# Windowed attention and gated linear recurrence with normalised input and output projections

A Trainium2 kernel in Tile, and a series of changes to it. Each change is traced through the code, then its result is given.

The kernel handles 2048 prompt tokens and 64 sample tokens in four superblocks. Each superblock's rows are normalised, transposed and split into high and low parts `xh` and `xl`, and `project` multiplies them with split weight tiles in three matmul passes per output range. Evacuation threads on the scalar and vector engines feed `attention` and `recurrence`, whose results go through `mixd` to an output projection built from the seven product matrices `wod`. A host-side `Plan` runs generators as threads and decides, with tokens and modelled times, the order in which instructions are written. Tile then gives out the slots and places the semaphores that order the engines.

## The inputs

The reference program's inputs, by name, type and shape:

~~~text
x_prompt: float32 [1, 2048, 1024]
x_sample: float32 [1, 64, 1024]
cache_attn_k: float32 [1, 1, 512, 8, 64]
cache_attn_v: float32 [1, 1, 512, 8, 64]
state_hgrn: float32 [1, 1, 4, 128, 128]
ln_in_g: float32 [1, 1024]
w_in: float32 [1, 1024, 4096]
rel_bias: float32 [1, 8, 257]
lb_gamma: float32 [2, 512]
hg_norm_g: float32 [1, 4, 128]
w_out: float32 [1, 1024, 1024]
ln_f_g: float32 [1024]
~~~

## The kernel

This version passes the check below. Parts that the changes do not touch are left out, as marked.

~~~python
from contextlib import ExitStack
import concourse.bass as bass
import concourse.tile as tile
from concourse import mybir
from concourse.masks import make_identity
from concourse._compat import with_exitstack
F32 = mybir.dt.float32
F32R = mybir.dt.float32r
U32 = mybir.dt.uint32
AF = mybir.ActivationFunctionType
ALU = mybir.AluOpType
ENG = mybir.EngineType
PSUM = bass.MemoryType.PSUM
DRAM = bass.MemoryType.DRAM
P = 128
D = 1024
KT = D // P
SEQ = 2048
DEC = 64
WIN = 512
NPAIR = 4
NHB = 4
EPS = 1e-6
WBUFS = 4
RAWB = 2
XNB = 3
PRB = 4
VTB = 3
BIG = 1e30
NEVER = 1e30
QUEUE = 800.0
SUPER = [
    (0, 512, [(0, 512)], [(0, 256), (256, 256)]),
    (512, 576, [(0, 256), (256, 320)], [(0, 256), (256, 320)]),
    (1024, 512, [(0, 512)], [(0, 256), (256, 256)]),
    (1536, 512, [(0, 512)], [(0, 256), (256, 256)]),
]
NMAX = 576
JOBS = [[(k, g) for g in range(4) for k in ("hf", "hq", "hi", "hg", "pg", "pq", "pk", "pv")] for _ in SUPER]
JOBS[-1][-12:] = [("hf", 3), ("hq", 3), ("pq", 2), ("pk", 2), ("pv", 2), ("hi", 3), ("hg", 3), ("pg", 2), ("pg", 3),
                  ("pq", 3), ("pk", 3), ("pv", 3)]
class Plan:
    def __init__(self):
        self.now = 0.0
        self.free = {"A": 0.0, "D": 0.0, "P": 0.0, "S": 0.0}
        self.threads = []
        self.count = 0
        self.stuck = 0
    def spawn(self, gen, prio=1):
        self.count += 1
        th = [prio, self.count, gen, None]
        self.threads.append(th)
        self.threads.sort(key=lambda t: t[:2])
        return th
    def _ready(self, want):
        if want is None:
            return True
        if callable(want):
            return want()
        return self._when(want) <= self.now
    def _when(self, want):
        if isinstance(want, tuple):
            return max(want[1], self.free[want[0]] - QUEUE)
        if isinstance(want, Tok):
            return want.when()
        return want
    def pump(self):
        moved = True
        any_ = False
        while moved:
            moved = False
            for th in list(self.threads):
                while self._ready(th[3]):
                    moved = any_ = True
                    try:
                        th[3] = next(th[2])
                        if th[3] is None:
                            th[3] = self.now + 1.0
                    except StopIteration:
                        self.threads.remove(th)
                        break
                if moved:
                    break
        return any_
    def skip(self):
        times = [self._when(th[3]) for th in self.threads if th[3] is not None and not callable(th[3])]
        times = [t for t in times if t < NEVER]
        self.stuck = 0 if times else self.stuck + 1
        assert self.stuck < 1000, "no thread can go on"
        self.now = max(self.now, min(times)) if times else self.now + 100.0
    def main(self, gen):
        for want in gen:
            self.pump()
            while not self._ready(want):
                if not self.pump() and not self._ready(want):
                    if not callable(want):
                        times = [self._when(th[3]) for th in self.threads if th[3] is not None and not callable(th[3])]
                        self.now = min(times + [self._when(want)])
                    else:
                        self.skip()
    def drain(self):
        while self.threads:
            if not self.pump():
                self.skip()
    def mm(self, n, slow=False):
        self.now += 10.0 + 1.66 * n if slow else 12.0 + n / 2.37
    def pe(self):
        return self.now + 400.0
    def _on(self, e, ns, t):
        start = max(self.now, self.free[e], t)
        self.free[e] = start + ns
        return start + ns + 150.0
    def act(self, n, t=0.0):
        return self._on("A", 150.0 + 0.87 * n, t)
    def dve(self, n, t=0.0):
        return self._on("D", 150.0 + 1.05 * n, t)
    def pool(self, n, t=0.0):
        return self._on("P", 300.0 + 1.6 * n, t)
    def dma(self, kbytes, t=0.0):
        start = max(self.now, self.free["S"], t)
        self.free["S"] = start + kbytes * 2.8
        return self.free["S"] + 3500.0
class Tok:
    def __init__(self, plan, n):
        self.plan = plan
        self.at = [0.0] * n
    @property
    def n(self):
        return sum(t <= self.plan.now for t in self.at)
    def when(self):
        return min(self.at) if self.at else NEVER
    def take(self):
        self.at.remove(min(self.at))
    def get(self):
        while not self.n:
            yield self
        self.take()
    def put(self, k=1, t=0.0):
        self.at += [t] * k
# ... lines 140 to 163 left out
):
# ... lines 165 to 172 left out
    cst = ctx.enter_context(tc.tile_pool(name="cst", bufs=1))
    wk = ctx.enter_context(tc.tile_pool(name="wk", bufs=2))
    dr = ctx.enter_context(tc.tile_pool(name="dr", bufs=1, space=DRAM))
    ps = ctx.enter_context(tc.tile_pool(name="ps", bufs=2, space=PSUM))
    C = Plan()
    uid = [0]
    def T(pool_, shape, dt, tag, **kw):
        uid[0] += 1
        return pool_.tile(list(shape), dt, tag=tag, name=f"{tag}_{uid[0]}", **kw)
    def psum(tag, shape=(P, 512), bufs=1):
        return T(ps, shape, F32, tag, bufs=bufs)
    def acc_ps():
        return psum("acc", bufs=2)
    def s_ps():
        return psum("s", (P, 2, 512))
    def tr_ps():
        return psum("tr", bufs=2)
    def f32(ap):
        return ap.bitcast(F32)
    def f32r(ap):
        return ap.bitcast(F32R)
    def mm(out, w, x, n, slow=False, **kw):
        pe.matmul(out, w, x, **kw)
        C.mm(n, slow)
    def transpose(out, x, idn):
        pe.transpose(out, x, idn)
        C.now += 110.0
    tk = {k: Tok(C, n) for k, n in dict(acc=2, s_ps=1, tr=2, pv=1, g=1, pr=PRB, ph=2, sig=2, vT=VTB, mixa=2,
                                     w=WBUFS, raw=RAWB, xn=XNB, kv=1, q=1, rec=1, sga=2, bias=1, gf=1, gi=1, gg=1,
                                     ck=1, slot=4, x4=0, x5=0).items()}
    ident = T(cst, [P, P], F32, "ident")
    make_identity(nc, ident)
    ones = T(cst, [P, P], F32R, "ones")
    mask = T(cst, [P, P], U32, "mask")
    eps_t = T(cst, [P, 1], F32, "eps")
    one_t = T(cst, [P, 1], F32, "one")
    reset = T(cst, [P, 512], F32, "reset")
    asb = T(cst, [P, 4, P], F32, "asb")
    g_norm = T(cst, [P, NHB], F32, "gnorm")
    lb = T(cst, [P, NHB], F32, "lb")
    oml = T(cst, [P, NHB], F32, "oml")
    lbg = T(cst, [P, 2, NHB], F32, "lbg")
    st_p = [None] * NHB
    have = set()
    def constants():
        pool.memset(eps_t, EPS)
        pool.memset(one_t, 1.0)
        maskf = asb[:, 0]
        pool.memset(maskf, 1.0)
        dve.tensor_copy(ones, maskf)
        pool.affine_select(out=maskf, in_=maskf, pattern=[[1, P]], compare_op=ALU.is_ge, fill=0.0,
                           base=0, channel_multiplier=-1)
        dve.tensor_copy(mask, maskf)
        pool.memset(reset, 1.0)
        pool.memset(reset.rearrange("p (b t) -> p b t", t=32)[:, :, 0:1], 0.0)
        pool.memset(asb, 0.0)
    def forget_bounds():
        yield lambda: x_there.get((0, 1, 1), (0, 0))[0] == 4
        lmx = T(cst, [P, NHB], F32, "lmx")
        le = T(cst, [P, 2, NHB], F32, "le")
        dve.tensor_tensor(lmx, lbg[:, 0], lbg[:, 1], ALU.max)
        for i in range(2):
            dve.tensor_sub(le[:, i], lbg[:, i], lmx)
        t = C.dve(300)
        yield "A", t
        act.activation(le, le, AF.Exp)
        t = C.act(8, t)
        yield "D", t
        dve.tensor_add(lmx, le[:, 0], le[:, 1])
        dve.reciprocal(lmx, lmx)
        dve.tensor_mul(lb, le[:, 0], lmx)
        dve.tensor_scalar(oml, lb, -1.0, 1.0, ALU.mult, ALU.add)
        C.dve(400, t)
        have.add("bounds")
    mixd = [T(dr, [8, P, b[1]], F32, f"mixd{i}") for i, b in enumerate(SUPER)]
    carry = [[T(dr, [P, 4, 512], F32, f"carry{s}_{p}") for p in range(NPAIR)] for s in range(len(SUPER) - 1)]
    biasd = [T(dr, [P, 2, 640], F32, f"biasd{p}") for p in range(NPAIR)]
    wd = [T(dr, [P, 2, KT, P], F32, f"wd{nt}") for nt in range(32)]
    wod = [T(dr, [P, 2, 4, 512], F32, f"wod{i}") for i in range(7)]
    pa = ctx.enter_context(tc.tile_pool(name="pa", bufs=1))
    px = ctx.enter_context(tc.tile_pool(name="px", bufs=1))
    stkG = ExitStack()
    pg = stkG.enter_context(tc.tile_pool(name="pg", bufs=1, side="right"))
    g_in = T(px, [P, D], F32, "gin")
    xh = T(px, [P, KT, NMAX], F32R, "xh")
    xl = T(px, [P, KT, NMAX], F32R, "xl")
    def w_pair():
        return T(px, [P, 2, KT, P], F32R, "w", bufs=WBUFS)
    def raw_tile():
        return T(px, [P, KT, P], F32, "wraw", bufs=RAWB)
    def rstd_of(ss, rows, n):
        r = T(wk, [P, 1], F32, "rstd", bufs=4)
        act.activation(r[:rows], ss[:rows], AF.Ln, bias=eps_t[:rows], scale=1.0 / n)
        act.activation(r[:rows], r[:rows], AF.Exp, scale=-0.5)
        return r
    def x_rows(sb, c, rows):
        if c < WIN:
            tok = SUPER[sb][0] + c
            return x_prompt[tok : tok + rows, :]
        return x_sample[:rows, :]
    x_there = {}
    x_left = {(-1, 0): True, (-1, 1): True}
    def x_tile(sb, half, c, here=None, gain=None):
        off, bn = SUPER[sb][3][half]
        rows = min(P, off + bn - c)
        if here is None:
            yield from tk["xn"].get()
            xn = T(px, [P, D], F32, "xn", bufs=XNB)
            sp.dma_start(xn[:rows], x_rows(sb, c, rows))
            t = C.dma(512)
        else:
            xn, t = here
        if half and not sb:
            yield lambda: x_there.get((0, 0, 0), (0, 0))[0] == 4
        yield "A", t
        yield from tk["ck"].get()
        junk = T(wk, [P, D], mybir.dt.bfloat16, "ck", bufs=1)
        ss = T(wk, [P, 1], F32, "ss", bufs=4)
        act.activation(junk[:rows], xn[:rows], AF.Square, accum_out=ss[:rows])
        r = rstd_of(ss, rows, D)
        tk["ck"].put()
        t = C.act(1700, t)
        if not sb:
            yield lambda: "gain" in have and (not half or x_there.get((0, 0, 1), (0, 0))[0] == 4)
        yield "D", t
        g = g_in[:rows] if gain is None else gain
        dve.scalar_tensor_tensor(xn[:rows], xn[:rows], r[:rows], g, ALU.mult, ALU.mult)
        t = C.dve(1070, t)
        yield lambda: x_left.get((sb - 1, half), False)
        yield t
        ends = []
        for k0 in (0, 4):
            tags = ("g", "tr") if sb else ("acc", "tr", "g", "pv")
            while not any(tk[x].n for x in tags):
                some = [tk[x].when() for x in tags]
                yield min(some) if min(some) < NEVER else C.now + 150.0
            tag = [x for x in tags if tk[x].n][0]
            tk[tag].take()
            pt = psum(tag, bufs={"g": 1, "pv": 1}.get(tag, 2))
            for kt in range(k0, k0 + 4):
                transpose(pt[:, (kt - k0) * P : (kt - k0) * P + rows], xn[:rows, kt * P : (kt + 1) * P],
                          ident[:rows, :rows])
            ends.append((k0, tag, pt, C.pe()))
            if k0 and here is None:
                tk["xn"].put(1, C.pe())
            C.spawn(x_split(sb, half, c, rows, *ends[-1]), 0 if sb or half else -1)
    def x_split(sb, half, c, rows, k0, tag, pt, t):
        yield "A", t
        src = pt.rearrange("p (j t) -> p j t", t=P)[:, :, :rows]
        dh = xh[:, k0 : k0 + 4, c : c + rows]
        dl = xl[:, k0 : k0 + 4, c : c + rows]
        act.copy(dh, src)
        t = C.act(512, t)
        there(sb, half, 0, t)
        yield "D", t
        dve.tensor_sub(dl, src, f32(dh))
        t = C.dve(512, t)
        tk[tag].put(1, t)
        there(sb, half, 1, t)
    def there(sb, half, part, t):
        n, last = x_there.get((sb, half, part), (0, 0.0))
        x_there[sb, half, part] = (n + 1, max(last, t))
    def x_ready(sb, half, part):
        tiles = (SUPER[sb][3][half][1] + P - 1) // P
        n, t = x_there.get((sb, half, part), (0, 0.0))
        return n == 2 * tiles and t <= C.now
# ... lines 339 to 344 left out
    def weights():
        for j, (sb, nt) in enumerate(order):
# ... lines 347 to 356 left out
            else:
                yield from tk["raw"].get()
                raw = raw_tile()
                sp.dma_start(raw, w_in[nt].rearrange("p (k n) -> p k n", k=KT))
                t, tok = C.dma(512), "raw"
            C.spawn(w_split(j, nt, raw, t, tok), 2)
    def w_split(j, nt, raw, t, tok):
        yield "P", t
        yield lambda: j == 0 or j - 1 in w_at
        yield from tk["w"].get()
        w = w_pair()
        if j == 0:
            pool.tensor_copy(w[:, 0], raw)
            t = C.pool(700, t)
        else:
            dve.tensor_copy(w[:, 0], raw)
            t = C.dve(540, t)
        th = t
        yield "P", t
        for k in range(0, KT, 2):
            pool.tensor_sub(w[:, 1, k : k + 2], raw[:, k : k + 2], f32(w[:, 0, k : k + 2]))
            t = C.pool(320, t)
            if k == 0:
                w_at[j] = (w, th, t + 2500.0)
            if k < KT - 2:
                yield "P", t - 300.0
        if tok:
            tk[tok].put()
        yield t
        sp.dma_start(wd[nt], f32(w))
        C.dma(1024)
    def out_weights():
        for a in range(4):
            for tag in ("raw", "raw", "xn", "xn"):
                yield from tk[tag].get()
            r0, r1 = (raw_tile().rearrange("p k n -> p (k n)") for _ in range(2))
            stage = [T(px, [P, D], F32, "xn", bufs=XNB) for _ in range(2)]
            sp.dma_start(r0, w_out[a * P : (a + 1) * P, :])
            sp.dma_start(r1, w_out[(a + 4) * P : (a + 5) * P, :])
            yield "A", C.dma(1024)
            b11, b12, b21, b22 = r0[:, :512], r0[:, 512:], r1[:, :512], r1[:, 512:]
            state = dict(n=0, t=C.now)
            cols = [slice(c, c + 256) for c in (0, 256)]
            def split(i, src):
                st = stage[state["n"] % 2]
                t = max(state["t"], state.get(state["n"] - 2, 0.0))
                state["n"] += 1
                for c in cols:
                    yield "A", t
                    act.copy(f32r(st[:, c]), src[:, c])
                    t = C.act(256, t)
                    yield "P", t
                    pool.tensor_sub(f32r(st[:, c.start + 512 : c.stop + 512]), src[:, c], st[:, c])
                    t = C.pool(320, t)
                sp.dma_start(wod[i][:, :, a], st.rearrange("p (h c) -> p h c", h=2))
                state["t"] = t
                state[state["n"] - 1] = C.dma(512, t) + 2000.0
            def minus(out, x, y):
                for c in cols:
                    yield "P", state["t"]
                    pool.tensor_sub(out[:, c], x[:, c], y[:, c])
                    state["t"] = C.pool(320, state["t"])
            yield from split(0, b11)
            yield from split(1, b21)
            yield from split(5, b22)
            yield from tk["ck"].get()
            t3 = T(wk, [P, 512], F32, "ck", bufs=1)
            yield from minus(t3, b22, b12)
            yield from split(4, t3)
            tk["ck"].put(1, state["t"])
            yield from minus(b12, b12, b11)
            yield from minus(b22, b22, b12)
            yield from minus(b21, b21, b22)
            for i, src in ((3, b12), (2, b22), (6, b21)):
                yield from split(i, src)
            for tag, n in (("raw", 2), ("xn", 2)):
                tk[tag].put(n, C.now + 4000.0)
            yield C.now + 6000.0
    def project(j, ranges, evac, close=True, ready=None):
        yield lambda: j in w_at
        w, th, tl = w_at[j]
        yield th
        if ready:
            yield lambda: ready(0)
        for off, bn in ranges:
            yield from tk["acc"].get()
            acc = acc_ps()
            n = 0
            for i, (wi, x) in enumerate(((0, xh), (0, xl), (1, xh))):
                if ready and i == 1:
                    yield lambda: ready(1)
                if i == 2:
                    yield tl
                for kt in range(KT):
                    mm(acc[:, :bn], w[:, wi, kt, :], x[:, kt, off : off + bn], bn,
                       start=(kt == 0 and i == 0), stop=(kt == KT - 1 and i == 2))
                    n += 1
                    if n % 2 == 0:
                        yield None
            C.spawn(evac(acc[:, :bn], off, bn, C.pe()), 0)
        if close:
            tk["w"].put(1, C.pe())
    def silu_to(dst, tok=None):
        def ev(acc, off, bn, t):
            if tok:
                yield lambda: tok()
            yield from tk["sig"].get()
            yield "A", t
            sig = T(wk, [P, 512], F32, "sig", bufs=2)
            act.activation(sig[:, :bn], acc, AF.Exp, scale=-1.0)
            act.activation(sig[:, :bn], sig[:, :bn], AF.Ln, bias=one_t)
            act.activation(sig[:, :bn], sig[:, :bn], AF.Exp, scale=-1.0)
            t = C.act(3.4 * bn, t)
            yield "D", t
            dve.tensor_mul(dst()[:, off : off + bn], acc, sig[:, :bn])
            t = C.dve(bn, t)
            tk["sig"].put(1, t)
            tk["acc"].put(1, t)
        return ev
    own = (slice(0, 64), slice(64, 128))
    QW = 704
    ql = T(pa, [P, 2, QW], F32R, "ql")
    def split_k(src, kd, c0, n, t):
        c = slice(c0, c0 + n)
        for h in range(2):
            act.copy(kd[own[h], h, c], src[own[h]])
            t = C.act(n, t)
            yield "D", t
            dve.tensor_sub(kd[own[1 - h], h, c], src[own[h]], f32(kd[own[h], h, c]))
            t = C.dve(n, t)
            if h == 0:
                yield "A", t - 300.0
    def split_v(src, v, t0, nt, rows, t):
        s4 = src.rearrange("p t (h d) -> p t h d", h=2)
        dh = v[:rows, t0 : t0 + nt, 0::3, :]
        act.copy(dh, s4)
        t = C.act(nt * P, t)
        yield "D", t
        dve.tensor_sub(v[:rows, t0 : t0 + nt, 1:3, :], s4, f32(dh))
        return C.dve(nt * P, t)
    def rows_out(src, out, row, nt, cols, t):
        rows = src.shape[0]
        s4 = src.rearrange("p (a t j) -> p t a j", a=4, t=nt)
        for i in range(nt):
            sp.dma_start(out[row + i * P : row + i * P + rows, cols].rearrange("p (a j) -> p a j", a=4), s4[:, i])
        return C.dma(nt * rows)
    def split_rows(src, v, t0, nt, rows, t):
        s = src.rearrange("p (h a t j) -> p h a t j", h=2, a=2, t=nt)
        hi = v[:rows, t0 : t0 + nt, 0::3, :].rearrange("p t h (a j) -> p h a t j", a=2)
        lo = v[:rows, t0 : t0 + nt, 1:3, :].rearrange("p t h (a j) -> p h a t j", a=2)
        for h in range(2):
            act.copy(hi[:, h], s[:, h])
        t = C.act(nt * P + 150, t)
        yield "D", t
        for h in range(2):
            dve.tensor_sub(lo[:, h], s[:, h], f32(hi[:, h]))
        return C.dve(nt * P + 60, t)
    def turn_blocks(dst, src, bn):
        full = bn // P * P
        if full:
            dve.transpose(dst[:, :full].rearrange("p (b t j) -> p t b j", b=4, j=32),
                          src[:, :full].rearrange("p (t b j) -> p t b j", b=4, j=32))
        if bn > full:
            dve.transpose(dst[:, full:bn], src[:, full:bn])
        return C.dve(bn + 60)
    def turn_rows(tile_, bn, t):
# ... lines 523 to 528 left out
        for c, n, nb in parts:
            uid[0] += 1
            room = dr.tile([nb * 32, 4, n // nb], F32, tag=f"way{uid[0]}", name=f"way{uid[0]}")
# ... lines 532 to 543 left out
    def turn_windows():
        sp.dma_start(wind, bass.AP(rel_rev.tensor, P - 1, [[383, 2 * NPAIR], [-1, P], [1, 256]]))
        C.dma(1024)
# ... lines 547 to 682 left out
        def sg():
            if d.sg is None:
                d.sg = T(pa, [P, NMAX], F32, "sga", bufs=2)
            return d.sg
        def sga_free():
            if d.sg is None and d.sg_t is None:
                if tk["sga"].n == 0:
                    return False
                tk["sga"].take()
                d.sg_t = True
            return True
        C.spawn(open_(), 1)
        gate = silu_to(sg, sga_free)
        def ev_g(acc, off, bn, t):
            yield from gate(acc, off, bn, t)
            d.sg_n += bn
# ... lines 699 to 728 left out
    def softmax_exp(s, nm, nk, out, t):
        sm = T(wk, [P, 1], F32, "sm", bufs=4)
        act.activation(s[:, :nk], s[:, :nk], AF.Exp, bias=nm[:, 0:1], scale=-1.0, accum_out=sm)
        t = C.act(nk + 300, t)
        yield "D", t
        dve.reciprocal(sm, sm)
        dve.tensor_scalar(s[:, :nk], s[:, :nk], sm, None, ALU.mult)
        t = C.dve(0.55 * nk + 150, t)
        out.append((s, t))
    def vcols(v, t, h, rows):
        return v[:rows, t, 2 * h : 2 * h + 2, :].rearrange("p s d -> p (s d)")
    def split_p(pt, ph, krows, wid, t):
        act.copy(ph[:krows, 0, :wid], pt[:krows, :wid])
        t = C.act(wid, t)
        yield "D", t
        dve.tensor_sub(ph[:krows, 1, :wid], pt[:krows, :wid], f32(ph[:krows, 0, :wid]))
        return C.dve(wid, t)
    turn = dict(given=0, tr=0, ph=0)
    def p_group(g, done, free_pr, me):
# ... lines 748 to 770 left out
        done.append((ph, t))
    def finish_pv(h, pv, mix, qn, t):
        hs, ls = own[h], own[1 - h]
        act.copy(mix[hs, :qn], pv[ls, 0, :qn])
        t = C.act(qn, t)
        yield "D", t
        for i in range(2):
            dve.tensor_add(mix[hs, :qn], mix[hs, :qn], pv[hs, i, :qn])
            t = C.dve(qn, t)
        return t
# ... lines 781 to 786 left out
        def piece(kt, b):
            pr = prs[b][0][0]
            nk = min(5, b0 + b + 1) * P
            first = b0 + b + 1 - nk // P
            return (pr, (kt - first) * P, b * P)
# ... lines 792 to 985 left out
    def head_jobs(sb, h):
# ... lines 987 to 991 left out
        def front():
            if r.front is None:
                if tk["gf"].n == 0:
                    return False
                tk["gf"].take()
                r.front = True
                r.qs = T(pg, [P, NMAX], F32, "gq")
                r.kk = T(pg, [P, NMAX], F32, "gk")
                r.bc = T(pg, [P, NMAX], F32, "gb")
            return True
# ... lines 1002 to 1045 left out
        def ifree():
            if r.gi is None:
                if tk["gi"].n == 0:
                    return False
                tk["gi"].take()
                r.gi = True
                r.iv = T(pg, [P, 5 * P], F32, "gi")
            return True
        def qd():
            return r.qs
        r.gg = None
        def gfree():
            if r.gg is None:
                if tk["gg"].n == 0:
                    return False
                tk["gg"].take()
                r.gg = True
                r.sg = T(pg, [P, NMAX], F32, "gg")
            return True
        def sgd():
            return r.sg
        def counted(ev, name):
            def run(acc, off, bn, t):
                yield from ev(acc, off, bn, t)
                setattr(r, name, getattr(r, name) + bn)
                r.t = max(r.t, C.now + 900.0)
            return run
        return r, dict(f=ev_f, q=counted(silu_to(qd, front), "q_n"), i=ev_i, g=counted(silu_to(sgd, gfree), "g_n"))
    def recurrence(r):
        sb, h = r.sb, r.h
        t0, n, blocks = SUPER[sb][:3]
        for bi, (off, bn) in enumerate(blocks):
            lastb = bi == len(blocks) - 1
            yield lambda: r.f_n >= off + bn and r.q_n >= off + bn
            yield r.t
            yield from tk["rec"].get()
            yield from rec_block(r, off, bn, lastb)
            tk["rec"].put()
        tk["gi"].put()
    def rec_block(r, off, bn, lastb):
        sb, h = r.sb, r.h
        t0, n = SUPER[sb][:2]
        qs, kk, bc = r.qs, r.kk, r.bc
        nb = bn // 32
        c = slice(off, off + bn)
        b3 = bc[:, c].rearrange("p (b t) -> p b t", t=32)
        def tmp(tag, dt=F32):
            return T(pg, [P, 512], dt, tag)
        def v3(t):
            return t[:, :bn].rearrange("p (b t) -> p b t", t=32)
# ... lines 1096 to 1127 left out
        E = v3(eb)[:, :, 31]
# ... lines 1129 to 1147 left out
            pool.tensor_copy(fq[:, :nprc, 1], E4[:, :, 2])
            pool.tensor_copy(fk[:, :nprc, 0], E4[:, :, 1])
        if bn % P:
            b = 4 * nprc
            pool.tensor_copy(pf[:, b + 1 : b + 2], E[:, b : b + 1])
            pool.tensor_copy(sf[:, b : b + 1], E[:, b + 1 : b + 2])
            tm(et[:, nprc : nprc + 1], E[:, b : b + 1], E[:, b + 1 : b + 2], ALU.mult)
        tp = C.pool(1200)
        yield td
        A = asb
        def bank():
            return psum("g").rearrange("p (c t) -> p c t", t=P)
        def merged():
            if nprc:
                yield slice(0, nprc), P
            if bn % P:
                yield slice(nprc, nprc + 1), DEC
        q2 = T(pg, [P, 4, 2, 32], F32, "q2")
        k2 = T(pg, [P, 4, 2, 32], F32, "k2")
        yield "D", tp
        if nprc:
# ... lines 1169 to 1222 left out
        S = None if t0 + off == 0 else st_p[h]
        outs = []
        for i, (cc, nbk, smp) in enumerate(chunks):
# ... lines 1226 to 1244 left out
            S = new
# ... lines 1246 to 1297 left out
    NPROD = 7
    ADDS = [[(0, 0)], [(0, 0)], [], [(0, 1), (1, 1)], [], [(0, 1)], [(1, 0)]]
# ... lines 1300 to 1310 left out
    def ready_rows(sb):
        n = SUPER[sb][1]
        return done_a.get(sb, 0) >= NPAIR * n and all(done_g.get((sb, h), 0) >= n for h in range(NHB))
    def residual():
        rooms = (("xn",), ("bias",), ("x4", "pr", "pr"), ("x5", "sga"))
        def free(tags):
            return (all(tk[t].n for t in tags) and (tags[0] == "xn" or "scores" in have)
                    and (tags[0] != "x4" or tk["pr"].n > 2))
# ... lines 1319 to 1326 left out
        if tags[0] == "x5":
            return more[0](), T(pa, [P, NMAX], F32, "sga", bufs=2)[:, :512], tags, None
        x = T(px, [P, D], F32, "xn", bufs=XNB) if tags[0] == "xn" else last_bias()
        return x[:, :512], x[:, 512:], tags, x
    def last_bias():
        return T(wk, [P, 2, 640], F32, "bias", bufs=1).rearrange("p a c -> p (a c)")[:, :D]
    def load_residual(res, src, rows):
        l, r, _, x = res
        if x is not None:
            sp.dma_start(x[:rows], src)
        else:
            sp.dma_start(l[:rows], src[:, :512])
            sp.dma_start(r[:rows], src[:, 512:])
        return C.dma(512 * rows / P)
    def out_load(i):
# ... lines 1342 to 1344 left out
        if i % 2 == 0:
            for tok in (c, c + P):
                yield from tk["raw"].get()
                mr = raw_tile()
                sp.dma_start(mr, mixd[sb][:, :, tok : tok + P].rearrange("f p t -> p f t"))
                C.dma(512)
                blocks += [mr[:, 0:4], mr[:, 4:8]]
            tags = dict(raw=2)
        else:
            yield lambda: "projected" in have
            for n, tag in enumerate(("sig", "sig", "vT", "vT")):
                yield from tk[tag].get()
                m = T(wk, [P, 512], F32, tag, bufs=VTB if tag == "vT" else 2).rearrange("p (k t) -> p k t", t=P)
                f, tok = 4 * (n % 2), c + P * (n // 2)
                sp.dma_start(m, mixd[sb][f : f + 4, :, tok : tok + P].rearrange("f p t -> p f t"))
                C.dma(256)
                blocks.append(m)
            tags = dict(sig=2, vT=2)
        t = C.now + 2500.0
        if i % 2 == 0:
            yield from tk["sga"].get()
            extra = T(pa, [P, NMAX], F32, "sga", bufs=2)[:, :512]
            tags["sga"] = 1
        else:
            yield from tk["vT"].get()
            extra = T(wk, [P, 512], F32, "vT", bufs=VTB)
            tags["vT"] = 3
        extra = extra.rearrange("p (k t) -> p k t", t=P)
        rows_at[i] = (blocks, extra, tags, max(t, C.free["S"] + 2000.0))
        o = outp[i] = dict(res=[], t=[], left=[[2, 3], [2, 2]], b0={}, first=set(), u=0, used=False, rows=P)
        o["y"] = [y_prompt[SUPER[sb][0] + c + k * P : SUPER[sb][0] + c + (k + 1) * P, :] for k in range(2)]
        for k in range(2):
            r = yield from residual()
            tok = c + k * P
            o["t"].append(load_residual(r, x_rows(sb, tok, P), P))
            o["res"].append(r)
    def out_parts(slot):
        used = set()
        for i, k in steps:
# ... lines 1384 to 1386 left out
            if i not in used:
                used.add(i)
                if i == 3:
                    C.spawn(sample_load(), 2)
                if 2 <= i + 1 < len(pairs):
                    C.spawn(out_load(i + 1), 2)
            yield lambda: i in rows_at
            (a11, a12, a21, a22), s2, tags, t = rows_at[i]
# ... lines 1395 to 1398 left out
            m = slot()
            src = (a11, a12, s2, a21, a11, a12, a22)[k]
            yield "A", t
            act.copy(m[0], src)
            t = C.act(512, t)
            C.spawn(out_low(i, k, m, src, t, tags), 0.5)
    def out_low(i, k, m, src, t, tags):
        e = "P" if i < 2 and k != 3 else "D"
        for c in (slice(0, 2), slice(2, 4)) if e == "P" else (slice(0, 4),):
# ... lines 1408 to 1429 left out
    def sample_load():
        yield lambda: ready_rows(1) and ready_rows(len(SUPER) - 1)
        yield from tk["pr"].get()
        mr = T(wk, [P, 640], F32, "pr", bufs=PRB)[:, : 8 * DEC].rearrange("p (k t) -> p k t", t=DEC)
        sp.dma_start(mr, mixd[1][:, :, WIN : WIN + DEC].rearrange("f p t -> p f t"))
        rows_at["s"] = (mr, C.dma(256))
        r = yield from residual()
        tx = load_residual(r, x_rows(1, WIN, DEC), DEC)
        outp["s"] = dict(res=[r], t=[tx], left=[[2, 2]], b0={}, first=set(), rows=DEC, y=[y_sample])
# ... lines 1439 to 1465 left out
    def out_step(i, k):
# ... lines 1467 to 1475 left out
        for kt in range(4):
            for a, b in ((0, 0), (1, 0), (0, 1)):
                mm(bank[1], m[a][:, kt], w(b, kt), 512, start=n == 0, stop=n == 11)
                n += 1
                if n % 2 == 0:
                    yield None
        tk["slot"].put(1, C.pe())
        C.spawn(out_adds(i, k, bank, C.pe()), 0)
    def out_add(o, tile_, half, part, t, e="D"):
        yield lambda: len(o["res"]) > tile_
        t = max(t, o["t"][tile_])
        x = o["res"][tile_][half]
        if e == "D":
# ... lines 1489 to 1493 left out
                yield "P", t
                pool.tensor_add(x[:, c], x[:, c], part[:, c])
                t = C.pool(320, t)
        o["left"][tile_][half] -= 1
        if o["left"][tile_][half] == 0:
            C.spawn(out_norm(o, tile_, half, t), 0)
        return t
    def out_adds(i, k, bank, t):
        o = outp[i]
        u = reset if i % 2 else asb.rearrange("p c t -> p (c t)")
        if k == 0:
            yield lambda: i < 2 or outp[i - 2]["u"] == 4
            yield "A", t
            act.copy(u, bank[1])
            o["u"] = 1
            C.act(512, t)
        elif k in (2, 4):
            yield lambda: o["u"] == k // 2
            yield "D", t
            if k == 4:
                yield lambda: o["used"]
            dve.tensor_add(u, u, bank[1])
            t = C.dve(512, t)
            o["u"] = 1 + k // 2
        for tile_, half in ADDS[k]:
            t = yield from out_add(o, tile_, half, bank[1], t)
        tk[bank[0]].put(1, t)
        if k == 2:
            yield from out_add(o, 0, 1, u, t, "P")
            o["used"] = True
        if k == 4:
            for tile_, half in ((1, 1), (1, 0)):
                t = yield from out_add(o, tile_, half, u, t, "P")
            o["u"] = 4
# ... lines 1528 to 1610 left out
    def program():
# ... lines 1612 to 1618 left out
        wr0 = [raw_tile(), raw_tile(), kroom[:, D : 2 * D].rearrange("p (k n) -> p k n", k=KT),
               vroom[:, :D].rearrange("p (k n) -> p k n", k=KT)]
        for tag, n in (("raw", 2), ("xn", 3), ("kv", 1)):
            for _ in range(n):
                tk[tag].take()
        landed = {}
        C.now = 900.0
        for what, i in (("x", 0), ("x", 1), ("w", 0), ("x", 2), ("w", 1), ("x", 3), ("w", 2), ("w", 3)):
            if what == "x":
                sp.dma_start(xr0[i], x_rows(0, i * P, P))
            else:
                sp.dma_start(wr0[i], w_in[order[i][1]].rearrange("p (k n) -> p k n", k=KT))
            landed[what, i] = C.dma(640) - 1800.0
        turn_windows()
        for i in range(4):
            raws[i] = (wr0[i], landed["w", i], "raw" if i < 2 else None)
        spin = psum("g")
        gps = s_ps()
        tk["g"].take()
        tk["s_ps"].take()
        C.now = 1400.0
        C._on("P", 4000.0, 0.0)
        def first_x():
            for c in range(4):
                C.spawn(x_tile(0, c // 2, c * P, (xr0[c], landed["x", c]),
                               gps.rearrange("p a c -> p (a c)")), 0)
            yield lambda: x_there.get((0, 1, 1), (0, 0))[0] == 4
            tk["xn"].put(3, C.now)
            yield "A", C.now
            act.copy(g_in, gps.rearrange("p a c -> p (a c)"))
            tk["s_ps"].put(1, C.act(1024))
            for a in (f32(ql[64:128, 0]), f32(ql[0:64, 1])):
                yield "P", 0.0
                pool.memset(a, 0.0)
                C.pool(300)
            yield lambda: 3 in w_at
            tk["kv"].put()
        def spinning():
            pe.matmul(spin[:, :P], ident, ident, start=True, stop=True)
        C.spawn(first_x(), 0)
        C.spawn(forget_bounds(), 1)
        C.spawn(weights(), 2)
        for _ in range(8):
            spinning()
            C.now += 330.0
            yield None
        for a in range(2):
            pe.matmul(gps[:, a], f32(ones)[0:1], g_in[0:1, a * 512 : a * 512 + 512], start=True, stop=True)
            C.now += 1000.0
            yield None
        have.add("gain")
        while tk["acc"].n == 2:
            spinning()
            C.now += 224.0
            yield None
        tk["g"].put()
        j = 0
        for sb in range(nsb):
            last = sb == nsb - 1
            halves = SUPER[sb][3]
            blocks = SUPER[sb][2]
            if sb == 2:
                C.spawn(out_weights(), 3)
            made = {}
            for u, (kind, g) in enumerate(JOBS[sb]):
                if u == len(JOBS[sb]) - 8:
                    if last:
                        C.spawn(out_load(0), 1.5)
                        C.spawn(out_load(1), 1.6)
                        for rows in (out_rows_w(), out_rows_g(), out_rows_x(), out_rows_a()):
                            C.spawn(rows, 2)
                    else:
                        for half in range(2):
                            off, bn = SUPER[sb + 1][3][half]
                            for c in range(off, off + bn, P):
                                C.spawn(x_tile(sb + 1, half, c), 0.5 + 0.1 * half)
                if (kind[0], g) not in made:
                    d, evs = made[kind[0], g] = (head_jobs if kind[0] == "h" else pair_jobs)(sb, g)
                    C.spawn((recurrence if kind[0] == "h" else attention)(d), 1)
                evac = made[kind[0], g][1][kind[1]]
                if u in (1, len(JOBS[sb]) - 1):
                    for half in range(2):
                        yield from project(j - 1, [halves[half]], before, half == 1,
                                           lambda part: x_ready(sb, half, part))
                        yield from project(j, [halves[half]], evac, half == 1,
                                           lambda part: x_ready(sb, half, part))
                        if u > 1:
                            x_left[sb, half] = True
                elif u not in (0, len(JOBS[sb]) - 2):
                    yield from project(j, blocks, evac)
                before = evac
# ... lines 1710 to 1712 left out
    def wo_load(k, w):
        for part in range(2):
            hi = w(part, None)
            for r, c in hi:
                sp.dma_start(f32(r), wod[k][:, part, c])
        wo[k] = (lambda part, kt: w(part, kt), C.dma(2048))
    def flat4(hi, lo):
        def w(part, kt):
            x = (hi, lo)[part]
            if kt is None:
                return [(x.rearrange("p (k n) -> p k n", k=4), slice(0, 4))]
            return x[:, kt * 512 : kt * 512 + 512]
        return w
    def out_rows_g():
# ... lines 1727 to 1729 left out
        pw = ctx.enter_context(tc.tile_pool(name="pw", bufs=1, side="right"))
        turns = [0]
        def slot():
            turns[0] += 1
            if turns[0] % 5 == 0:
                c = slice(8 * 512, 9 * 512)
                return [x.rearrange("p k n -> p (k n)")[:, c].rearrange("p (k t) -> p k t", t=P) for x in (xh, xl)]
            m = T(pw, [P, 2, 4, P], F32R, "slot", bufs=4)
            return m[:, 0], m[:, 1]
# ... lines 1739 to 1742 left out
    def out_rows_w():
        yield lambda: len(order) - 1 in w_at
        for k in (1, 2):
            ws = []
            for _ in range(2):
                yield from tk["w"].get()
                ws.append(w_pair().rearrange("p a k n -> p (a k n)"))
            wo_load(k, flat4(*ws))
    def out_rows_x():
        yield lambda: (len(SUPER) - 1, 1) in x_left
        sp.dma_start(g_in, ln_f_g.rearrange("(o d) -> o d", o=1).broadcast_to([P, D]))
        hi = xh.rearrange("p k n -> p (k n)")
        lo = xl.rearrange("p k n -> p (k n)")
        tk["slot"].put()
        yield lambda: 1 in rows_at
        for k in (3, 4):
            c = slice((k - 3) * 2048, (k - 2) * 2048)
            wo_load(k, flat4(hi[:, c], lo[:, c]))
    def halves_of(hs, ls):
        def w(part, kt):
            x = (hs, ls)[part]
            if kt is None:
                return [(x[i], slice(2 * i, 2 * i + 2)) for i in range(2)]
            return x[kt // 2][:, kt % 2]
        return w
# ... lines 1768 to 1783 left out
_INS = ['x_prompt', 'x_sample', 'cache_attn_k', 'cache_attn_v', 'state_hgrn', 'ln_in_g', 'w_in',
        'rel_bias', 'lb_gamma', 'hg_norm_g', 'w_out', 'ln_f_g']
_OUTS = [((2048, 1024), 'float32'), ((64, 1024), 'float32'), ((512, 512), 'float32'), ((512, 512), 'float32'),
         ((4, 128, 128), 'float32'), ((64, 512), 'float32'), ((64, 512), 'float32'), ((4, 128, 128), 'float32')]
_SHAPES = [(1, 2048, 1024), (1, 64, 1024), (1, 1, 512, 8, 64), (1, 1, 512, 8, 64), (1, 1, 4, 128, 128),
# ... lines 1789 to 1812 left out
def kernel(**inputs):
# ... lines 1814 to 1820 left out
    for name in _INS:
        a = _np.ascontiguousarray(_layout(name, _np.asarray(inputs[name])))
        arrays[f"in_{name}_dram"] = a
        args.append(nc.dram_tensor(f"in_{name}_dram", a.shape, _mybir.dt.from_np(a.dtype), kind="ExternalInput").ap())
    for i, (shape, dtype) in enumerate(_OUTS):
        dt = _mybir.dt.from_np(_np.dtype(dtype))
        args.append(nc.dram_tensor(f"out_{i}_dram", shape, dt, kind="ExternalOutput").ap())
# ... lines 1828 to 1832 left out
~~~

## The check

Each version is built for the chip and then run in the instruction-level simulator with its race detector on. The run must end, and the outputs must be finite and agree with the reference within bounds. A version can fail by a data race (a PSUM bank conflict among them), a semaphore race, a deadlock, NaN or inf, wrong values, a read of memory that it has not written, or a refusal by the build. The simulator fills memory that was never written with NaN and refuses most reads of bytes that still belong to an earlier tile. Tile gives a tile its slot at its first write; tiles of one tag take their slots in the order in which the code first writes them, while other ready work may be reordered; a deadlock over slots is found when the kernel is built.

## Change 1, to the kernel above

~~~diff
--- before.py
+++ after.py
@@ -304,8 +304,7 @@
         for k0 in (0, 4):
             tags = ("g", "tr") if sb else ("acc", "tr", "g", "pv")
             while not any(tk[x].n for x in tags):
-                some = [tk[x].when() for x in tags]
-                yield min(some) if min(some) < NEVER else C.now + 150.0
+                yield min((tk[x] for x in tags), key=Tok.when)
             tag = [x for x in tags if tk[x].n][0]
             tk[tag].take()
             pt = psum(tag, bufs={"g": 1, "pv": 1}.get(tag, 2))
@@ -391,6 +390,7 @@
                 yield from tk[tag].get()
             r0, r1 = (raw_tile().rearrange("p k n -> p (k n)") for _ in range(2))
             stage = [T(px, [P, D], F32, "xn", bufs=XNB) for _ in range(2)]
+            t3 = T(wk, [P, 512], F32, "ck", bufs=1)
             sp.dma_start(r0, w_out[a * P : (a + 1) * P, :])
             sp.dma_start(r1, w_out[(a + 4) * P : (a + 5) * P, :])
             yield "A", C.dma(1024)
@@ -419,11 +419,7 @@
             yield from split(0, b11)
             yield from split(1, b21)
             yield from split(5, b22)
-            yield from tk["ck"].get()
-            t3 = T(wk, [P, 512], F32, "ck", bufs=1)
             yield from minus(t3, b22, b12)
-            yield from split(4, t3)
-            tk["ck"].put(1, state["t"])
             yield from minus(b12, b12, b11)
             yield from minus(b22, b22, b12)
             yield from minus(b21, b21, b22)
@@ -1691,7 +1687,7 @@
                         for half in range(2):
                             off, bn = SUPER[sb + 1][3][half]
                             for c in range(off, off + bn, P):
-                                C.spawn(x_tile(sb + 1, half, c), 0.5 + 0.1 * half)
+                                C.spawn(x_tile(sb + 1, half, c), 0.5)
                 if (kind[0], g) not in made:
                     d, evs = made[kind[0], g] = (head_jobs if kind[0] == "h" else pair_jobs)(sb, g)
                     C.spawn((recurrence if kind[0] == "h" else attention)(d), 1)
~~~

This change makes `x_tile` wait on the earliest `Tok`, requests `t3` at the top of each `out_weights` pass without the `ck` token, removes the `split(4, t3)` call, and gives both halves' `x_tile` threads priority 0.5. Two things are to be checked: whether `t3` and `junk` use the single `ck` slot in turn, and whether every `wod` buffer that `wo_load` reads has been written.

`t3` gets its slot at its first write, the first `pool.tensor_sub` of `minus(t3, b22, b12)`. Two such writes of 256 columns each are now its only accesses. They need only `b22` and `b12`, which the DMAs into `r1` and `r0` bring, and nothing that comes from a `junk` tile. A `junk` written in between waits for the slot and then gets it, so the two pass it in turn even without the token.

`wod` has seven buffers, 0 to 6, and `split` stores into them with `sp.dma_start(wod[i][:, :, a], ...)`. A pass now calls `split` with 0, 1 and 5, then with 3, 2 and 6. Index 4 appears in none of the four passes.

`out_rows_x` still runs `for k in (3, 4)`, and `wo_load` copies `wod[4][:, part, c]`, 128 × 4 × 512 elements per part, into `xh` and `xl`. Every one of them is memory that was never written, which the simulator holds as NaN. A chip would load leftover bytes as that product's weights, so its outputs would be wrong too.

Verdict: it produces NaN or inf.

Result: the version produced NaN or inf.

~~~text
NonfiniteError: wod4_68_140 has 262144 nan elements, 100%
~~~

## Change 2, to the kernel above

This one passes the check and is taken as given; some later changes start from it.

~~~diff
--- before.py
+++ after.py
@@ -45,7 +45,6 @@
         self.free = {"A": 0.0, "D": 0.0, "P": 0.0, "S": 0.0}
         self.threads = []
         self.count = 0
-        self.stuck = 0
     def spawn(self, gen, prio=1):
         self.count += 1
         th = [prio, self.count, gen, None]
@@ -85,9 +84,8 @@
     def skip(self):
         times = [self._when(th[3]) for th in self.threads if th[3] is not None and not callable(th[3])]
         times = [t for t in times if t < NEVER]
-        self.stuck = 0 if times else self.stuck + 1
-        assert self.stuck < 1000, "no thread can go on"
-        self.now = max(self.now, min(times)) if times else self.now + 100.0
+        assert times, "no thread can go on"
+        self.now = max(self.now, min(times))
     def main(self, gen):
         for want in gen:
             self.pump()
@@ -304,8 +302,7 @@
         for k0 in (0, 4):
             tags = ("g", "tr") if sb else ("acc", "tr", "g", "pv")
             while not any(tk[x].n for x in tags):
-                some = [tk[x].when() for x in tags]
-                yield min(some) if min(some) < NEVER else C.now + 150.0
+                yield min((tk[x] for x in tags), key=Tok.when)
             tag = [x for x in tags if tk[x].n][0]
             tk[tag].take()
             pt = psum(tag, bufs={"g": 1, "pv": 1}.get(tag, 2))
@@ -387,10 +384,11 @@
         C.dma(1024)
     def out_weights():
         for a in range(4):
-            for tag in ("raw", "raw", "xn", "xn"):
+            for tag in ("raw", "raw", "xn", "xn", "ck"):
                 yield from tk[tag].get()
             r0, r1 = (raw_tile().rearrange("p k n -> p (k n)") for _ in range(2))
             stage = [T(px, [P, D], F32, "xn", bufs=XNB) for _ in range(2)]
+            t3 = T(wk, [P, 512], F32, "ck", bufs=1)
             sp.dma_start(r0, w_out[a * P : (a + 1) * P, :])
             sp.dma_start(r1, w_out[(a + 4) * P : (a + 5) * P, :])
             yield "A", C.dma(1024)
@@ -419,17 +417,13 @@
             yield from split(0, b11)
             yield from split(1, b21)
             yield from split(5, b22)
-            yield from tk["ck"].get()
-            t3 = T(wk, [P, 512], F32, "ck", bufs=1)
             yield from minus(t3, b22, b12)
-            yield from split(4, t3)
-            tk["ck"].put(1, state["t"])
             yield from minus(b12, b12, b11)
             yield from minus(b22, b22, b12)
             yield from minus(b21, b21, b22)
-            for i, src in ((3, b12), (2, b22), (6, b21)):
+            for i, src in ((4, t3), (3, b12), (2, b22), (6, b21)):
                 yield from split(i, src)
-            for tag, n in (("raw", 2), ("xn", 2)):
+            for tag, n in (("raw", 2), ("xn", 2), ("ck", 1)):
                 tk[tag].put(n, C.now + 4000.0)
             yield C.now + 6000.0
     def project(j, ranges, evac, close=True, ready=None):
@@ -1691,7 +1685,7 @@
                         for half in range(2):
                             off, bn = SUPER[sb + 1][3][half]
                             for c in range(off, off + bn, P):
-                                C.spawn(x_tile(sb + 1, half, c), 0.5 + 0.1 * half)
+                                C.spawn(x_tile(sb + 1, half, c), 0.5)
                 if (kind[0], g) not in made:
                     d, evs = made[kind[0], g] = (head_jobs if kind[0] == "h" else pair_jobs)(sb, g)
                     C.spawn((recurrence if kind[0] == "h" else attention)(d), 1)
~~~

## Change 3, on top of change 2

~~~diff
--- before.py
+++ after.py
@@ -25,7 +25,7 @@
 RAWB = 2
 XNB = 3
 PRB = 4
-VTB = 3
+VTB = 2
 BIG = 1e30
 NEVER = 1e30
 QUEUE = 800.0
@@ -205,7 +205,7 @@
     eps_t = T(cst, [P, 1], F32, "eps")
     one_t = T(cst, [P, 1], F32, "one")
     reset = T(cst, [P, 512], F32, "reset")
-    asb = T(cst, [P, 4, P], F32, "asb")
+    asb = [T(cst, [P, 4, P], F32, f"asb{i}") for i in range(2)]
     g_norm = T(cst, [P, NHB], F32, "gnorm")
     lb = T(cst, [P, NHB], F32, "lb")
     oml = T(cst, [P, NHB], F32, "oml")
@@ -215,7 +215,8 @@
     def constants():
         pool.memset(eps_t, EPS)
         pool.memset(one_t, 1.0)
-        maskf = asb[:, 0]
+        pool.memset(asb[1][0:1, 0], 1.0)
+        maskf = asb[0][:, 0]
         pool.memset(maskf, 1.0)
         dve.tensor_copy(ones, maskf)
         pool.affine_select(out=maskf, in_=maskf, pattern=[[1, P]], compare_op=ALU.is_ge, fill=0.0,
@@ -223,7 +224,7 @@
         dve.tensor_copy(mask, maskf)
         pool.memset(reset, 1.0)
         pool.memset(reset.rearrange("p (b t) -> p b t", t=32)[:, :, 0:1], 0.0)
-        pool.memset(asb, 0.0)
+        pool.memset(asb[0], 0.0)
     def forget_bounds():
         yield lambda: x_there.get((0, 1, 1), (0, 0))[0] == 4
         lmx = T(cst, [P, NHB], F32, "lmx")
@@ -1065,6 +1066,7 @@
                 r.t = max(r.t, C.now + 900.0)
             return run
         return r, dict(f=ev_f, q=counted(silu_to(qd, front), "q_n"), i=ev_i, g=counted(silu_to(sgd, gfree), "g_n"))
+    batch_no = [0]
     def recurrence(r):
         sb, h = r.sb, r.h
         t0, n, blocks = SUPER[sb][:3]
@@ -1148,7 +1150,8 @@
             tm(et[:, nprc : nprc + 1], E[:, b : b + 1], E[:, b + 1 : b + 2], ALU.mult)
         tp = C.pool(1200)
         yield td
-        A = asb
+        A = asb[batch_no[0] % 2]
+        batch_no[0] += 1
         def bank():
             return psum("g").rearrange("p (c t) -> p c t", t=P)
         def merged():
@@ -1348,7 +1351,7 @@
             yield lambda: "projected" in have
             for n, tag in enumerate(("sig", "sig", "vT", "vT")):
                 yield from tk[tag].get()
-                m = T(wk, [P, 512], F32, tag, bufs=VTB if tag == "vT" else 2).rearrange("p (k t) -> p k t", t=P)
+                m = T(wk, [P, 512], F32, tag, bufs=2).rearrange("p (k t) -> p k t", t=P)
                 f, tok = 4 * (n % 2), c + P * (n // 2)
                 sp.dma_start(m, mixd[sb][f : f + 4, :, tok : tok + P].rearrange("f p t -> p f t"))
                 C.dma(256)
@@ -1360,9 +1363,7 @@
             extra = T(pa, [P, NMAX], F32, "sga", bufs=2)[:, :512]
             tags["sga"] = 1
         else:
-            yield from tk["vT"].get()
-            extra = T(wk, [P, 512], F32, "vT", bufs=VTB)
-            tags["vT"] = 3
+            extra = reset
         extra = extra.rearrange("p (k t) -> p k t", t=P)
         rows_at[i] = (blocks, extra, tags, max(t, C.free["S"] + 2000.0))
         o = outp[i] = dict(res=[], t=[], left=[[2, 3], [2, 2]], b0={}, first=set(), u=0, used=False, rows=P)
@@ -1494,7 +1495,7 @@
         return t
     def out_adds(i, k, bank, t):
         o = outp[i]
-        u = reset if i % 2 else asb.rearrange("p c t -> p (c t)")
+        u = asb[i % 2].rearrange("p c t -> p (c t)")
         if k == 0:
             yield lambda: i < 2 or outp[i - 2]["u"] == 4
             yield "A", t
@@ -1685,7 +1686,7 @@
                         for half in range(2):
                             off, bn = SUPER[sb + 1][3][half]
                             for c in range(off, off + bn, P):
-                                C.spawn(x_tile(sb + 1, half, c), 0.5)
+                                C.spawn(x_tile(sb + 1, half, c), 0.5 + 0.1 * half)
                 if (kind[0], g) not in made:
                     d, evs = made[kind[0], g] = (head_jobs if kind[0] == "h" else pair_jobs)(sb, g)
                     C.spawn((recurrence if kind[0] == "h" else attention)(d), 1)
~~~

This change lowers `VTB` to 2, makes `asb` two buffers that `rec_block` alternates and `out_adds` uses for `u`, lets odd `out_load` calls use `reset` as `extra`, and gives half 1 `x_tile` threads priority 0.6. Two things are to be checked: whether `reset` has no remaining reader of its old contents when overwritten, and whether `asb[1]` holds the values `rec_block` relies on.

`extra = reset` stands in the odd branch of `out_load`, behind `yield lambda: "projected" in have`. `out_load(1)` is spawned only where `last` is true, in the fourth superblock. The second place is used already in superblock 0, where `rec_block` is called for one head after another, so it is met first.

In the version it starts from, `pool.memset(asb, 0.0)` zeroes the one buffer over all four blocks, and each `rec_block` takes it with `A = asb`. Now `constants` ends with `pool.memset(asb[0], 0.0)`. There `asb[1]` receives only `pool.memset(asb[1][0:1, 0], 1.0)`: 128 of its 128 × 4 × 128 = 65,536 elements.

`batch_no` starts at 0 and grows by one per call, so the second `rec_block` takes `asb[1]`. The zeros that `A` stands on are missing: of the other 65,408 elements, those that `rec_block` does not itself write have no writer, and the full write `act.copy(u, bank[1])` belongs to the output phase. That call reads unwritten memory. A chip would use leftover bytes, so the harm is real there as well.

Verdict: it reads memory that it has not written, or goes out of bounds.

Result: the version read memory that it had not written, or went out of bounds.

~~~text
RuntimeError: Attempt to read data for sbuf tensor asb1_8_80 (id: 13) accessed memory that's partially uninitialized
~~~

## Change 4, on top of change 2

This one passes the check and is taken as given; later changes start from it.

~~~diff
--- before.py
+++ after.py
@@ -25,7 +25,7 @@
 RAWB = 2
 XNB = 3
 PRB = 4
-VTB = 3
+VTB = 2
 BIG = 1e30
 NEVER = 1e30
 QUEUE = 800.0
@@ -205,7 +205,7 @@
     eps_t = T(cst, [P, 1], F32, "eps")
     one_t = T(cst, [P, 1], F32, "one")
     reset = T(cst, [P, 512], F32, "reset")
-    asb = T(cst, [P, 4, P], F32, "asb")
+    asb = [T(cst, [P, 4, P], F32, f"asb{i}") for i in range(2)]
     g_norm = T(cst, [P, NHB], F32, "gnorm")
     lb = T(cst, [P, NHB], F32, "lb")
     oml = T(cst, [P, NHB], F32, "oml")
@@ -215,7 +215,8 @@
     def constants():
         pool.memset(eps_t, EPS)
         pool.memset(one_t, 1.0)
-        maskf = asb[:, 0]
+        pool.memset(asb[1][0:1, 0], 1.0)
+        maskf = asb[0][:, 0]
         pool.memset(maskf, 1.0)
         dve.tensor_copy(ones, maskf)
         pool.affine_select(out=maskf, in_=maskf, pattern=[[1, P]], compare_op=ALU.is_ge, fill=0.0,
@@ -223,7 +224,7 @@
         dve.tensor_copy(mask, maskf)
         pool.memset(reset, 1.0)
         pool.memset(reset.rearrange("p (b t) -> p b t", t=32)[:, :, 0:1], 0.0)
-        pool.memset(asb, 0.0)
+        pool.memset(asb[0], 0.0)
     def forget_bounds():
         yield lambda: x_there.get((0, 1, 1), (0, 0))[0] == 4
         lmx = T(cst, [P, NHB], F32, "lmx")
@@ -1065,6 +1066,7 @@
                 r.t = max(r.t, C.now + 900.0)
             return run
         return r, dict(f=ev_f, q=counted(silu_to(qd, front), "q_n"), i=ev_i, g=counted(silu_to(sgd, gfree), "g_n"))
+    batch_no = [0]
     def recurrence(r):
         sb, h = r.sb, r.h
         t0, n, blocks = SUPER[sb][:3]
@@ -1148,7 +1150,8 @@
             tm(et[:, nprc : nprc + 1], E[:, b : b + 1], E[:, b + 1 : b + 2], ALU.mult)
         tp = C.pool(1200)
         yield td
-        A = asb
+        A = asb[batch_no[0] % 2]
+        batch_no[0] += 1
         def bank():
             return psum("g").rearrange("p (c t) -> p c t", t=P)
         def merged():
@@ -1348,7 +1351,7 @@
             yield lambda: "projected" in have
             for n, tag in enumerate(("sig", "sig", "vT", "vT")):
                 yield from tk[tag].get()
-                m = T(wk, [P, 512], F32, tag, bufs=VTB if tag == "vT" else 2).rearrange("p (k t) -> p k t", t=P)
+                m = T(wk, [P, 512], F32, tag, bufs=2).rearrange("p (k t) -> p k t", t=P)
                 f, tok = 4 * (n % 2), c + P * (n // 2)
                 sp.dma_start(m, mixd[sb][f : f + 4, :, tok : tok + P].rearrange("f p t -> p f t"))
                 C.dma(256)
@@ -1360,9 +1363,7 @@
             extra = T(pa, [P, NMAX], F32, "sga", bufs=2)[:, :512]
             tags["sga"] = 1
         else:
-            yield from tk["vT"].get()
-            extra = T(wk, [P, 512], F32, "vT", bufs=VTB)
-            tags["vT"] = 3
+            extra = reset
         extra = extra.rearrange("p (k t) -> p k t", t=P)
         rows_at[i] = (blocks, extra, tags, max(t, C.free["S"] + 2000.0))
         o = outp[i] = dict(res=[], t=[], left=[[2, 3], [2, 2]], b0={}, first=set(), u=0, used=False, rows=P)
@@ -1494,7 +1495,7 @@
         return t
     def out_adds(i, k, bank, t):
         o = outp[i]
-        u = reset if i % 2 else asb.rearrange("p c t -> p (c t)")
+        u = asb[i % 2].rearrange("p c t -> p (c t)")
         if k == 0:
             yield lambda: i < 2 or outp[i - 2]["u"] == 4
             yield "A", t
@@ -1641,7 +1642,7 @@
             yield "A", C.now
             act.copy(g_in, gps.rearrange("p a c -> p (a c)"))
             tk["s_ps"].put(1, C.act(1024))
-            for a in (f32(ql[64:128, 0]), f32(ql[0:64, 1])):
+            for a in (f32(ql[64:128, 0]), f32(ql[0:64, 1]), asb[1]):
                 yield "P", 0.0
                 pool.memset(a, 0.0)
                 C.pool(300)
@@ -1657,7 +1658,7 @@
             C.now += 330.0
             yield None
         for a in range(2):
-            pe.matmul(gps[:, a], f32(ones)[0:1], g_in[0:1, a * 512 : a * 512 + 512], start=True, stop=True)
+            pe.matmul(gps[:, a], asb[1][0:1, 0], g_in[0:1, a * 512 : a * 512 + 512], start=True, stop=True)
             C.now += 1000.0
             yield None
         have.add("gain")
~~~

## Change 5, on top of change 4

~~~diff
--- before.py
+++ after.py
@@ -303,7 +303,8 @@
         for k0 in (0, 4):
             tags = ("g", "tr") if sb else ("acc", "tr", "g", "pv")
             while not any(tk[x].n for x in tags):
-                yield min((tk[x] for x in tags), key=Tok.when)
+                some = [tk[x].when() for x in tags]
+                yield min(some) if min(some) < NEVER else C.now + 150.0
             tag = [x for x in tags if tk[x].n][0]
             tk[tag].take()
             pt = psum(tag, bufs={"g": 1, "pv": 1}.get(tag, 2))
@@ -385,7 +386,7 @@
         C.dma(1024)
     def out_weights():
         for a in range(4):
-            for tag in ("raw", "raw", "xn", "xn", "ck"):
+            for tag in ("raw", "raw", "xn", "xn"):
                 yield from tk[tag].get()
             r0, r1 = (raw_tile().rearrange("p k n -> p (k n)") for _ in range(2))
             stage = [T(px, [P, D], F32, "xn", bufs=XNB) for _ in range(2)]
~~~

This change returns the wait in `x_tile` to a time, with a 150-unit retry when no token has one, and drops `ck` from the tokens `out_weights` takes at the start of each pass. Two things are to be checked: whether the `x_tile` wait resumes once a listed tag is free, and whether the `ck` token count keeps `t3` and `junk` from needing the single slot at once.

`some` holds one `when()` per tag, and the thread yields its minimum, or `C.now + 150.0` where every entry is `NEVER`. Both are finite times, so `pump` or `skip` reaches them. On waking, `while not any(tk[x].n for x in tags)` tests every listed tag again; a token taken by another thread in the meantime only makes a new time. The wait goes on at the first waking that finds a tag free, and `skip` can always count it.

`ck` starts at 1, and `x_tile` takes and returns it with no yield between. `out_weights` takes none but still puts one back per pass, so the count climbs from 1 to 5 and holds no `junk` back. A `junk` may be emitted between `minus(t3, b22, b12)` and `split(4, t3)`.

The slot itself orders the two as long as no `junk` is first written there. A `junk` written there would wait for `t3`'s release, while `t3`'s remaining readers need as data only `t3` and `stage[1]`, which `split(1, b21)` has already written and stored, but their `act.copy` would stand behind that `junk` on the scalar engine under `tc.manual_schedule`. None needs that `junk` as data. In the other order, `junk` has one access and then frees the slot. Likely no `junk` is written there, so no circle forms, and neither tile loses data.

Verdict: it passes the check.

Result: the version passed the check.
